# A change to a kernel

A Trainium2 kernel in raw Bass. Each change is traced through the code before it is run; then its result is given, and at the end why.

## The inputs

From the reference program:

~~~python
D_MODEL = 1024
BATCH = 1
SEQ = 256
DEPTH = 1
DEC_BATCH = 8
DEC_SEQ = 4
PAST_LEN = 1024
PAGE_SIZE = 128
ATTN_WIDTH = D_MODEL // 2
SSM_WIDTH = D_MODEL - ATTN_WIDTH
HEAD_DIM = 64
N_HEADS = ATTN_WIDTH // HEAD_DIM
DILATED_GROUPS = ((128, 1), (512, 4), (2048, 16))
MAX_WINDOW = max(w for w, _ in DILATED_GROUPS)
SSM_GROUP = 16
N_SSM_GROUPS = SSM_WIDTH // SSM_GROUP
SSM_STATE = 64
MIX_IN = 3 * ATTN_WIDTH + SSM_WIDTH
N_EXPERTS = 32
TOP_K = 4
D_FF = D_MODEL
SWIGLU_LIMIT = 7.0
SWIGLU_ALPHA = 1.702
MOE_BLOCK = 128
RMS_EPS = 1e-5
NEG_INF = -1e30
kernel_name = "hymba_dilated_s5_moe_step"
~~~

The reference program's inputs, by name, type and shape:

~~~text
x_prompt: float32 [1, 256, 1024]
x_sample: float32 [8, 4, 1024]
cache_k: float32 [1, 8, 1024, 8, 64]
cache_v: float32 [1, 8, 1024, 8, 64]
state_ssm_re: float32 [1, 8, 32, 64]
state_ssm_im: float32 [1, 8, 32, 64]
norm_mix_g: float32 [1, 1024]
w_in: float32 [1, 1024, 2048]
attn_out_norm_g: float32 [1, 512]
ssm_a_re: float32 [1, 32, 64]
ssm_a_im: float32 [1, 32, 64]
ssm_log_dt: float32 [1, 32]
ssm_b_re: float32 [1, 32, 64, 16]
ssm_b_im: float32 [1, 32, 64, 16]
ssm_c_re: float32 [1, 32, 16, 64]
ssm_c_im: float32 [1, 32, 16, 64]
ssm_d: float32 [1, 32, 16]
w_glu: float32 [1, 512, 512]
b_glu: float32 [1, 512]
ssm_out_norm_g: float32 [1, 512]
w_out: float32 [1, 1024, 1024]
norm_ffn_g: float32 [1, 1024]
w_router: float32 [1, 1024, 32]
b_router: float32 [1, 32]
w_moe1: float32 [1, 32, 1024, 2048]
b_moe1: float32 [1, 32, 2048]
w_moe2: float32 [1, 32, 1024, 1024]
b_moe2: float32 [1, 32, 1024]
norm_final_g: float32 [1024]
~~~

## The kernel

This version passes the check below. Parts that the changes do not touch are left out, as marked.

~~~python
from contextlib import ExitStack
import numpy as np
import concourse.bass as bass
from concourse import mybir
F32 = mybir.dt.float32
I32 = mybir.dt.int32
U32 = mybir.dt.uint32
ALU = mybir.AluOpType
ACT = mybir.ActivationFunctionType
AX = mybir.AxisListType.X
P = 128
D = 1024
J = D // P
SEQ, NB, NSEQ = 256, 8, 4
NS = NB * NSEQ
NTOK = SEQ + NS
TILES = [(0, P), (P, P), (SEQ, NS)]
# ... lines 18 to 21 left out
NEXP, TOPK, DFF = 32, 4, 1024
CAP = 32
NQ = D // (P // CAP)
CHUNKS = -(-NTOK // CAP)
NI = 16
HALF = SEQ // 2
EPS = 1e-5
ALPHA, LIMIT = 1.702, 7.0
# ... lines 30 to 37 left out
NPIECE = 12
NSLOT = 20
TURNS = 5
C_ID, C_GM, C_TRI, C_BP, C_BS, C_IOTA, C_QM = 0, 128, 256, 384, 768, 1600, 1984
C_STACK = 2048
C_TIE, C_PLACE, C_COL = 2080, 2112, 2144
C_ALL = 2146
APART = C_ALL - C_BP
FIXED = 2
# ... lines 47 to 51 left out
def constants():
# ... lines 53 to 63 left out
    for half in range(2):
        at = C_BS + 512 + 160 * half
        c[:, at:at + P] = window_bias(qpos - (16 * (r % 32) + r // 32)[None, :])
        s = np.arange(NS)[None, :]
        same = (half * 4 + p // 8 % 4) == s // NSEQ
        c[:, at + P:at + 160] = np.where(same, window_bias(qpos - (PAST + s % NSEQ)), NEG)
    c[:, C_IOTA:C_IOTA + 384] = np.arange(384)
    c[:, C_GM:C_GM + P] = (f // 16) % 2 == p // 64
    k = np.arange(NB * 8)[None, :]
# ... lines 73 to 79 stand in the diff
    return c
def places():
    spread = sorted(range(NEXP - FIXED), key=lambda i: int(format(i + 1, "05b")[::-1], 2))
    rank = list(range(NEXP))
    for r, i in enumerate(spread):
        rank[FIXED + i] = FIXED + r
    return np.array(rank)
def decoder_step(nc, I, O):
    with ExitStack() as ctx:
# ... lines 89 to 108 left out
        ident = con[:, C_ID:C_ID + P]
# ... lines 110 to 113 left out
        stack = con[:, C_STACK:C_STACK + NEXP]
        x = sb("x", [P, 3, D])
        accT = sb("accT", [P, J, NTOK])
# ... lines 117 to 120 left out
        xn = uni[:, 0:3 * D].rearrange("p (t d) -> p t d", t=3)
# ... lines 122 to 124 left out
        def moe_buf(n):
            at[0] += n
            return uni[:, at[0] - n:at[0]]
        sel = moe_buf(3 * CAP).rearrange("p (t s) -> p t s", t=3)
        selg = moe_buf(3 * P).rearrange("p (t q s) -> p t q s", t=3, s=CAP)
        pick = moe_buf(CAP)
        xs = moe_buf(NQ)
# ... lines 132 to 138 stand in the diff
        b1_rows = uni[:, 6464:6464 + 512]
        e_tmp = tmp[:, 0:2048].rearrange("p (a i t) -> p a i t", a=2, i=NI)
        scb = uni[:, 4608:5376].rearrange("p (b n) -> p b n", b=2)
        prb = uni[:, 5376:6144].rearrange("p (b n) -> p b n", b=2)
        ptb = uni[:, 6144:6912].rearrange("p (b n) -> p b n", b=2)
# ... lines 144 to 151 left out
        b2_rows = kvr_flat[0:3 * NEXP, 2048:2048 + D]
        g_last = kvr_flat[:, 2048:2048 + D]
# ... lines 154 to 189 left out
        wr = low_buf(J * NEXP).rearrange("p (j e) -> p j e", j=J)
        vec = sb("vec", [P, 64])
        gmx, dsk, bgl, gat, gss = (vec[:, 0:8], vec[:, 8:12], vec[:, 12:16], vec[:, 16:20], vec[:, 20:24])
        bro = sb("bro", [P, NEXP])
        ones = sb("ones", [P, P])
# ... lines 195 to 198 left out
        lgT = uni[:, 4608:4608 + NTOK]
        kvb = kvg.rearrange("p (b t) -> p b t", b=4)
        st = sb("st", [P, 96])
        gT = sb("gT", [3 * NEXP, P])
        rt_s = routing[:, 0:576].rearrange("p (t k e) -> p t k e", t=3, k=6)
# ... lines 204 to 206 left out
        cnt = sb("cnt", [P, NEXP], I32)
        blk_n = sb("blk_n", [P, NEXP], I32)
        nblk = sb("nblk", [P, 2, NEXP])
        names_o = sb("names_o", [P, NEXP], I32)
        put = oh[0:NEXP, 0, :, :]
        rank = st[0:NEXP, 80:84]
        tie_row, place_row = con[0:NEXP, C_TIE:C_TIE + NEXP], con[0:NEXP, C_PLACE:C_PLACE + NEXP]
        tie_col, name_col = con[0:NEXP, C_COL:C_COL + 1], con[0:NEXP, C_COL + 1:C_COL + 2]
        ps = ctx.enter_context(nc.psum_tensor("ps", [P, 8, 512], F32))
        names = """x con prm win0 win1 wglu wout late gff kload0 kload1 vload0 vload1 vload2 vload3 out ss ms
# ... lines 217 to 226 stand in the diff
        def bc(ap, shape):
            return ap.broadcast_to(shape)
        def keys_to(n):
            rt = n % 5
            return kT4[:, :, P * rt:P * rt + P] if rt < 4 else kT1[:, :, 0:P]
        block = ctx.enter_context(nc.Block())
        def slot(turn, k):
            return slots[(NPIECE * turn + k) % NSLOT]
        def landed(turn, k):
            return s_w[(NPIECE * turn + k) % NSLOT]
# ... lines 237 to 246 left out
        def run_experts(eng, block_of, named=False):
            done = eng.alloc_register()
            eng.reg_mov(done, 0)
            def expert(turn, e, before):
                count = eng.value_load(cnt[0:1, bass.ds(e, 1)], min_val=1, max_val=NTOK)
                name = expert_at(eng, e) if named else None
                with eng.Fori(0, 2 * CAP, CAP) as p:
                    with eng.If(count > p):
                        with eng.Fori(p, 2 * p + CAP, CAP) as o:
                            with eng.If(count > 2 * o - p):
                                with eng.Fori(2 * o - p, 6 * o - 4 * p + CAP, CAP) as c:
                                    with eng.If(count > c):
                                        n = eng.snap(done, min_val=0, max_val=NEXP * CHUNKS)
                                        first = nc.s_assert_within(c, 0, CHUNKS * CAP - CAP, skip_runtime_bounds_check_because="p, o, c of the three loops give 0; 1, 2; 3 to 8 times CAP")
                                        block_of(n, turn, name, before, first)
                                        eng.reg_add(done, done, 1)
            with nc.Fori(0, NEXP // TURNS, engines=[eng.engine], hint_back_edge=eng is nc.tensor) as g:
                for turn in range(TURNS):
# ... lines 265 to 271 stand in the diff
            sp.dma_start(x[0:NS, 2, :], I["x_sample"].rearrange("b t d -> (b t) d")).then_inc(S["x"], 16)
            sp.dma_start(con[:, 0:2 * P], I["con"][:, 0:2 * P]).then_inc(S["con"], 16)
            def small(dst, src):
                sp.dma_start(dst, src).then_inc(S["prm"], 16)
            def late(dst, src):
                sp.dma_start(dst, src).then_inc(S["late"], 16)
            wv = I["w_in"][0].rearrange("(p j) (g n) -> p g j n", j=J, g=4)
            with nc.allow_non_contiguous_dma(reason="parameters of a few hundred words"):
                sp.dma_start(gmx, I["norm_mix_g"][0].rearrange("(p j) -> p j", j=J)).then_inc(S["gmx"], 16)
                small(ld[0:NI, 0:2], I["ssm_log_dt"][0].rearrange("(i g) -> i g", g=2))
# ... lines 282 to 296 left out
            sp.dma_start(con[:, 2 * P:], I["con"][:, 2 * P:]).then_inc(S["con_rest"], 16)
            for g in range(3):
                sp.dma_start(w_in[:, g, :, :], wv[:, g]).then_inc(S["win1"], 16)
            sp.dma_start(w_glu[:, :, :], I["w_glu"][0].rearrange("(j p) n -> p j n", p=P)).then_inc(S["wglu"], 16)
            sp.dma_start(wr[:, :, :], I["w_router"][0].rearrange("(p j) n -> p j n", j=J)).then_inc(S["wglu"], 16)
# ... lines 302 to 324 left out
            sp.dma_start(w_out, I["w_out"][0].rearrange("(j p) n -> p j n", p=P)).then_inc(S["wout"], 16)
# ... lines 326 to 332 left out
            for a, nm in enumerate("kv"):
                sp.dma_start(O[nm + "_p"].rearrange("a b (t p) h e -> p (a b t) (h e)", p=P), kv_rows[:, a, 0:2, :]).then_inc(S["out"], 16)
                sp.dma_start(O[nm + "_s"].rearrange("a b t h e -> (a b t) (h e)"), kv_rows[0:NS, a, 2, :]).then_inc(S["out"], 16)
            sp.wait_ge(S["sto"], 1)
            for r, nm in enumerate(("re_p", "im_p")):
                sp.dma_start(O[nm].rearrange("a b (i g) n -> (a b i) (g n)", g=2), st_out[0:NI, r, :]).then_inc(S["out"], 16)
            for r, nm in enumerate(("re_s", "im_s")):
                sp.dma_start(O[nm].rearrange("a b (i g) n -> (a b i) (g n)", g=2), st_out[:, 2 + r, :]).then_inc(S["out"], 16)
            sp.wait_ge(S["pv"], 2)
            sp.dma_start(g_row, I["norm_ffn_g"].broadcast_to([P, D])).then_inc(S["gff"], 16)
            def fill(n):
                turn, k = divmod(n, NPIECE)
                sp.dma_start(slots[n], piece(turn, k)).then_inc(landed(turn, k), 16)
# ... lines 346 to 349 left out
            for t in range(3):
                sp.dma_start(b2_rows[NEXP * t:NEXP * t + NEXP, :], I["b_moe2"][0]).then_inc(S["b2"], 16)
# ... lines 352 to 356 left out
            sp.wait_ge(S["wo_ps"], 3)
            for q in range(4):
                sp.dma_start(b1_rows[32 * q:32 * q + 32, :].rearrange("p (g n) -> p g n", g=2),
                             I["b_moe1"][0].rearrange("e (g q n) -> e q g n", g=2, q=4)[:, q]).then_inc(S["b2"], 16)
            for n in range(12, 18):
                fill(n)
            sp.wait_ge(S["lgT"], 1)
# ... lines 364 to 376 stand in the diff
            def blocks_ahead(e):
                return sp.value_load(blk_n[0:1, bass.ds(e, 1)], min_val=0, max_val=NEXP * CHUNKS)
            sp.wait_ge(S["blks"], 1)
            with sp.Fori(0, whole // TURNS) as g:
                for turn in range(TURNS):
                    e = g * TURNS + turn
                    ahead = blocks_ahead(e)
                    following = [expert_at(sp, e + 1), expert_at(sp, e + 2)]
                    for k in range(NPIECE):
                        refill(turn, following, k, ahead)
            for turn in range(whole % TURNS + 1):
                e = whole // TURNS * TURNS + turn
                ahead = blocks_ahead(e)
# ... lines 390 to 399 stand in the diff
            def link(ins):
                chain[0] += 1
                ins.then_inc(S["chain_p"], 1)
                pool.wait_ge(S["chain_p"], chain[0])
            tt = pool.tensor_tensor
            pool.memset(rt_s[:, :, :, :], 0.0)
# ... lines 406 to 471 left out
                pool.wait_ge(S["hhi"], i + 1)
                ins = pool.tensor_copy(hf[:, :, i:i + 1], ssm_h[:, b, :, SEQ - 1:SEQ])
            ins.then_inc(S["hfin"], 1)
            pool.wait_ge(S["glu_ps"], 4)
            pool.memset(h[:, 2, :], 0.0).then_inc(S["zero"], 1)
# ... lines 477 to 484 stand in the diff
            chain = [0]
            A = act.activation
            act.wait_ge(S["x"], 32)
            act.wait_ge(S["init"], 1)
            for t, (_, n) in enumerate(TILES):
                ins = A(xn[0:n, t, :], x[0:n, t, :], ACT.Square, accum_out=st[0:n, t:t + 1])
            ins.then_inc(S["ss"], 1)
            act.wait_ge(S["ms"], 1)
            A(st[:, 3:6], st[:, 3:6], ACT.Sqrt).then_inc(S["rt"], 1)
            def features_out(j):
                act.wait_ge(S["xT_ps"], j + 1)
                A(accT[:, j, :], ps[:, 4 + j % 4, 0:NTOK], ACT.Copy, scale=gmx[:, j:j + 1]).then_inc(S["xT_a"], 1)
# ... lines 497 to 508 left out
            for n, c in enumerate([12, 13, 14, 15] + list(range(12))):
                if n == 3:
                    act.wait_ge(S["bT_ps"], 1)
                    A(bT[:, :, :], ps[:, 0:2, :], ACT.Copy).then_inc(S["bT"], 1)
                act.wait_ge(S["proj"], n + 1)
                A(qkvu[:, c, :], ps[:, 4 + n % 2, 0:NTOK], ACT.Copy).then_inc(S["proj_ev"], 1)
                if n == 4:
                    act.wait_ge(S["bus_ps"], 1)
                    A(bus.rearrange("p (k n c) -> p n k c", k=4, n=4), ps[:, 0:4, 0:256].rearrange("p n (k c) -> p n k c", k=4), ACT.Copy).then_inc(S["bus"], 1)
            act.wait_ge(S["proj_ev"], 16)
            A(kT1[:, :, P:P + NS], qkvu[:, 4:8, SEQ:], ACT.Copy).then_inc(S["kown"], 1)
            for n in range(6):
                a, t = divmod(n, 3)
                rows = TILES[t][1]
                act.wait_ge(S["kvr_ps"], n + 1)
                A(kv_rows[0:rows, a, t, :], ps[0:rows, 4 + n % 2, :], ACT.Copy).then_inc(S["kvr"], 1)
            def key_tile(n):
# ... lines 526 to 528 left out
                A(keys_to(n), ps[:, 4 + n % 2, :].rearrange("p (c n) -> p c n", c=4), ACT.Copy).then_inc(S["ktA"], 1)
# ... lines 530 to 533 left out
            def sample_exp(half):
                act.wait_ge(S["nms"], half + 1)
                A(p_s[half], s_s, ACT.Exp, bias=st[:, 73:74], accum_out=st[:, 74:75]).then_inc(S["exs"], 1)
            def prompt_exp(hh):
# ... lines 538 to 540 left out
                A(prb[:, b, P:], scb[:, b, P:], ACT.Exp, bias=st[:, 13 + 2 * b:14 + 2 * b], accum_out=st[:, 17 + 2 * b:18 + 2 * b]).then_inc(S["ex"], 1)
            def prompt_out(hh):
                act.wait_ge(S["pt_ps"], hh + 1)
                A(ptb[:, hh % 2, :], ps[:, 6 + hh % 2, 0:3 * P], ACT.Copy).then_inc(S["pt"], 1)
            def probs_out(half):
# ... lines 546 to 548 left out
                A(p_T[0:NS, 640:768], ps[0:NS, 1, P:2 * P], ACT.Copy).then_inc(S["pts"], 1)
            def rows_of(half):
                act.wait_ge(S["pv"], half + 1)
                A(o_s[half], ps[:, 2, :], ACT.Copy).then_inc(S["o_ev"], 1)
# ... lines 553 to 580 left out
            A(st_out[:, 2:4, :], ps[:, 1, 2 * P:4 * P].rearrange("p (r n) -> p r n", r=2), ACT.Copy).then_inc(S["sto"], 1)
            for b in range(4):
                act.wait_ge(S["glu_ps"], b + 1)
                A(kvb[:, b, :], ps[:, 4 + b, 0:NTOK], ACT.Sigmoid, bias=bgl[:, b:b + 1]).then_inc(S["glu"], 1)
                if b == 0:
                    act.wait_ge(S["aTs"], 4)
                    A(sqa, aT[:, :, :], ACT.Square).then_inc(S["sqA"], 1)
            act.wait_ge(S["ms"], 2)
            A(st[:, 36:42], st[:, 36:42], ACT.Sqrt).then_inc(S["rt"], 1)
            def pairs(bank):
                return ps[:, bank, :].rearrange("p (a n) -> p a n", a=2)
            def early_out(jj):
                act.wait_ge(S["hT_ps"], jj + 1)
                A(accT[:, 2 * jj:2 * jj + 2, 0:P], pairs(jj)[:, :, 0:P], ACT.Copy)
                A(accT[:, 2 * jj:2 * jj + 2, SEQ:], pairs(jj)[:, :, P:P + NS], ACT.Copy).then_inc(S["xT_a"], 1)
            for k, t in enumerate(SERVED):
# ... lines 597 to 600 left out
                act.wait_ge(S["x2"], k + 1)
                b0 = 0 if t == 0 else 6
                A(ps[0:n, b0:b0 + 2, :], x[0:n, t, :].rearrange("p (a n) -> p a n", a=2), ACT.Square, accum_out=st[0:n, 48 + t:49 + t]).then_inc(S["ss3"], 1)
                act.wait_ge(S["ms3"], k + 1)
                A(st[:, 51 + t:52 + t], st[:, 51 + t:52 + t], ACT.Sqrt).then_inc(S["rt3"], 1)
            early_out(2)
            early_out(3)
            act.wait_ge(S["hT_ps"], 5)
            A(accT[:, 0:4, P:2 * P], ps[:, 4, :].rearrange("p (a n) -> p a n", a=4), ACT.Copy).then_inc(S["xT_a"], 1)
            act.wait_ge(S["hT_ps"], 6)
            act.wait_ge(S["hs3"], 1)
            for t, (_, n) in enumerate(TILES):
                ins = A(h[0:n, t, :], h[0:n, t, :], ACT.Copy, scale=st[0:n, 54 + t:55 + t])
            ins.then_inc(S["hs3"], 1)
# ... lines 615 to 635 stand in the diff
        @block.vector
        def _(dve):
            chain = [0]
            def link(ins):
                chain[0] += 1
                ins.then_inc(S["chain_v"], 1)
                dve.wait_ge(S["chain_v"], chain[0])
            tt, ts, stt = dve.tensor_tensor, dve.tensor_scalar, dve.scalar_tensor_tensor
            dve.memset(ones[:, :], 1.0)
            dve.memset(xb[:, :, :], 0.0)
            dve.memset(st[:, :], 1.0).then_inc(S["init"], 1)
            dve.wait_ge(S["ss"], 1)
            ts(st[:, 3:6], st[:, 0:3], 1.0 / D, EPS, ALU.mult, ALU.add).then_inc(S["ms"], 1)
# ... lines 649 to 659 left out
            def features_out(j):
                dve.wait_ge(S["xT_ps"], j + 1)
                ts(accT[:, j, :], ps[:, 4 + j % 4, 0:NTOK], gmx[:, j:j + 1], None, ALU.mult).then_inc(S["xT_d"], 1)
# ... lines 663 to 675 left out
            ts(two, two, PI_IN, -PI_IN, ALU.min, ALU.max).then_inc(S["red"], 1)
# ... lines 677 to 683 left out
            stt(cT[:, 1, :].rearrange("p (b n) -> p b n", b=4), ps[:, 3, :].rearrange("p (b n) -> p b n", b=4), -1.0, gm4, ALU.mult, ALU.mult).then_inc(S["xn"], 1)
# ... lines 685 to 709 left out
            for g in range(2):
                rows = slice(64 * g, 64 * g + 64)
# ... lines 712 to 794 left out
            def sample_normalise(half):
                dve.wait_ge(S["exs"], half + 1)
                link(dve.reciprocal(st[:, 75:76], st[:, 74:75]))
                ts(p_s[half], p_s[half], st[:, 75:76], None, ALU.mult).then_inc(S["pns"], 1)
# ... lines 799 to 843 left out
            for half in range(2):
                for g in range(2):
                    rows = slice(64 * g, 64 * g + 64)
                    dst = aT[rows, :, SEQ + 16 * half:SEQ + 16 * half + 16].rearrange("p c (b t) -> p c b t", t=NSEQ)
                    dve.tensor_copy(dst, sel_o[rows, half, :, :, g, :]).then_inc(S["aTs"], 1)
            dve.wait_ge(S["sqA"], 1)
            dve.wait_ge(S["aTs"], 4)
            tt(aT[:, :, :], aT[:, :, :], bc(gat.unsqueeze(2), [P, 4, NTOK]), ALU.mult).then_inc(S["mixa"], 1)
            dve.tensor_reduce(sums[:, 0, :], sqa.rearrange("p b t -> p t b"), AX, ALU.add)
            for b in range(4):
                dve.wait_ge(S["glu"], b + 1)
                link(tt(sqs[:, b, :], yS[:, b, :], kvb[:, b, :], ALU.mult))
                stt(kvb[:, b, :], yS[:, b, :], gss[:, b:b + 1], kvb[:, b, :], ALU.mult, ALU.mult).then_inc(S["mix"], 1)
            link(tt(sqs, sqs, sqs, ALU.mult))
            dve.tensor_reduce(sums[:, 1, :], sqs.rearrange("p b t -> p t b"), AX, ALU.add).then_inc(S["sq"], 1)
            dve.wait_ge(S["ssq"], 1)
            for t, (_, n) in enumerate(TILES):
                ins = ts(st[0:n, 36 + 2 * t:38 + 2 * t], ps[0:n, 5, 2 * t:2 * t + 2], 1.0 / 512, EPS, ALU.mult, ALU.add)
            ins.then_inc(S["ms"], 1)
            dve.wait_ge(S["rt"], 2)
            link(dve.reciprocal(st[:, 42:48], st[:, 36:42]))
            for k, t in enumerate(SERVED):
                n = TILES[t][1]
                dve.wait_ge(S["wo_ps"], k + 1)
                if t == 2:
# ... lines 869 to 875 left out
                    ins.then_inc(S["x2"], 1)
                else:
                    b0 = 4 * t
                    xv = x[0:n, t, :].rearrange("p (a n) -> p a n", a=2)
                    link(stt(xv, ps[0:n, b0:b0 + 2, :], st[0:n, 42 + 2 * t:43 + 2 * t], xv, ALU.mult, ALU.add))
                    stt(xv, ps[0:n, b0 + 2:b0 + 4, :], st[0:n, 43 + 2 * t:44 + 2 * t], xv, ALU.mult, ALU.add).then_inc(S["x2"], 1)
                if k == 0:
                    dve.wait_ge(S["gff"], 16)
                    dve.wait_ge(S["zero"], 2)
                dve.wait_ge(S["x2"], k + 1)
                tt(h[0:n, t, :], x[0:n, t, :], g_row[0:n, :], ALU.mult).then_inc(S["h"], 1)
                dve.wait_ge(S["ss3"], k + 1)
                ts(st[:, 51 + t:52 + t], st[:, 48 + t:49 + t], 1.0 / D, EPS, ALU.mult, ALU.add).then_inc(S["ms3"], 1)
                dve.wait_ge(S["rt3"], k + 1)
                ins = dve.reciprocal(st[:, 54 + t:55 + t], st[:, 51 + t:52 + t])
            ins.then_inc(S["hs3"], 1)
            dve.wait_ge(S["hs3"], 1)
# ... lines 893 to 904 stand in the diff
            link(ins)
            for t, (_, n) in enumerate(TILES):
                ins = dve.max_index(tidx[0:n, t, :], top[0:n, t, 0:8], lg[0:n, t, :])
            link(ins)
            link(dve.tensor_copy(top[:, :, 16:20], tidx[:, :, 0:4]))
            tt(es, lg, bc(top[:, :, 0:1], [P, 3, NEXP]), ALU.subtract).then_inc(S["rout"], 1)
            o1 = oh
            link(tt(o1, bc(iota[:, 0:NEXP].unsqueeze(1).unsqueeze(1), [P, 3, TOPK, NEXP]), bc(top[:, :, 16:20].unsqueeze(3), [P, 3, TOPK, NEXP]), ALU.is_equal))
            dve.tensor_reduce(masks, o1.rearrange("p t k e -> p t e k"), AX, ALU.add).then_inc(S["mask"], 1)
            dve.wait_ge(S["mask"], 1)
            dve.wait_ge(S["gex"], 1)
            link(tt(es, es, masks, ALU.mult))
            link(dve.tensor_reduce(top[:, :, 24:25], es, AX, ALU.add))
            link(dve.reciprocal(top[:, :, 25:26], top[:, :, 24:25]))
            tt(es, es, bc(top[:, :, 25:26], [P, 3, NEXP]), ALU.mult).then_inc(S["gates"], 1)
            dve.wait_ge(S["gates"], 1)
            def by_expert(table, u, n):
                return table[0:n, :, u].rearrange("p e t -> p t e")
# ... lines 923 to 996 stand in the diff
            pe.wait_ge(S["con"], 16)
            pe.wait_ge(S["xn"], 1)
            def features(j):
                if j >= 4:
                    pe.wait_ge(S["xT_a"] if j % 2 else S["xT_d"], j // 2 - 1)
                for t, (t0, n) in enumerate(TILES):
                    ins = tp(ps[:, 4 + j % 4, t0:t0 + n], xn[0:n, t, j::J], ident[0:n, 0:n])
# ... lines 1004 to 1043 left out
            def bu(i):
                rows = slice(32 * (i % 4), 32 * (i % 4) + 32)
# ... lines 1046 to 1051 left out
            def bu_samples():
                for i in range(NI):
                    rows, blk = slice(32 * (i % 4), 32 * (i % 4) + 32), i // 4
# ... lines 1055 to 1070 left out
            def kv_tokens(n):
                a, t = divmod(n, 3)
                t0, rows = TILES[t]
# ... lines 1074 to 1097 left out
            def scores(b):
# ... lines 1099 to 1107 left out
                for hp in range(4):
                    ins = mm(ps[32 * hp:32 * hp + 32, 1, 0:P + NS], qz[:, hp, b, :], kT1[:, hp, :], start=(b % 4 == 0), stop=(b % 4 == 3),
                             skip_group_check=True)
# ... lines 1111 to 1151 left out
            def prompt_scores(hh):
                b, hp, rows = hh % 2, hh // 2, slice(64 * (hh % 2), 64 * (hh % 2) + 64)
# ... lines 1154 to 1163 left out
            def prompt_values(hh):
                b, hp, rows = hh % 2, hh // 2, slice(64 * (hh % 2), 64 * (hh % 2) + 64)
# ... lines 1166 to 1234 left out
            ins.then_inc(S["wo_ps"], 1)
            def mixed_rows(t, a):
                t0, src = TILES[t][0], (aT, kvb)[a]
# ... lines 1238 to 1249 left out
            ins.then_inc(S["ssq"], 1)
            mixed_rows(0, 1).then_inc(S["wo_ps"], 1)
            pe.wait_ge(S["x2"], 1)
            pe.wait_ge(S["ms"], 2)
            pe.wait_ge(S["ss3"], 1)
            pe.wait_ge(S["glu"], 4)
            mixed_rows(1, 0)
            mixed_rows(1, 1).then_inc(S["wo_ps"], 1)
            pe.wait_ge(S["h"], 2)
            pe.wait_ge(S["ss3"], 2)
            for j in range(J):
                at = 256 * (j % 2)
                tp(ps[:, j // 2, at:at + P], h[:, 0, j::J], ident)
                ins = tp(ps[:, j // 2, at + P:at + P + NS], h[0:NS, 2, j::J], ident[0:NS, 0:NS])
                if j % 2:
                    ins.then_inc(S["hT_ps"], 1)
            pe.wait_ge(S["h"], 3)
            for j in range(J):
                ins = tp(ps[:, 4 + j // 4, P * (j % 4):P * (j % 4) + P], h[:, 1, j::J], ident)
                if j % 4 == 3:
                    ins.then_inc(S["hT_ps"], 1)
            pe.wait_ge(S["xT_a"], 4 + 5)
            pe.wait_ge(S["xT_d"], 4 + 1)
# ... lines 1273 to 1324 stand in the diff
                        ins = mm(hidden(q), xe[:, k % 2, quarter(k // 2)], slot(turn, k)[:, :, NQ * q:NQ * q + NQ], start=False, stop=(k == 7),
                                 skip_group_check=True)
                    return ins
# ... lines 1328 to 1353 stand in the diff
                    if k == 7:
# ... lines 1355 to 1372 stand in the diff
                    ins = second_product(k)
                    if k == NPIECE - 1:
# ... lines 1375 to 1389 stand in the diff
_OUTS = [("y_p", (1, SEQ, D)), ("y_s", (NB, NSEQ, D)), ("k_p", (1, 1, SEQ, H, HD)), ("v_p", (1, 1, SEQ, H, HD)),
         ("re_p", (1, 1, 32, 64)), ("im_p", (1, 1, 32, 64)), ("k_s", (1, NB, NSEQ, H, HD)), ("v_s", (1, NB, NSEQ, H, HD)),
         ("re_s", (1, NB, 32, 64)), ("im_s", (1, NB, 32, 64))]
def kernel(**inputs):
    import numpy as _np
# ... lines 1395 to 1398 left out
    arrays, ins, outs = {}, {}, {}
# ... lines 1400 to 1402 left out
        ins[name] = nc.dram_tensor(f"in_{name}_dram", a.shape, _mybir.dt.from_np(a.dtype), kind="ExternalInput").ap()
# ... lines 1404 to 1408 left out
~~~

## The check

Each version is built for the chip and then run in the instruction-level simulator with its race detector on. The run must end, and the outputs must be finite and agree with the reference within bounds. A version can fail by a data race, a semaphore race, a deadlock, NaN or inf, wrong values, a read of memory that it has not written, or a refusal by the build. The simulator fills memory that was never written with NaN and refuses most reads of bytes that still belong to an earlier tile.

## Change 1, to the kernel above

~~~diff
--- before.py
+++ after.py
@@ -73,7 +73,7 @@
     c[:, C_QM:C_QM + NB * 8] = (k % 8 // 2 == k // 8 % 4) & (k % 2 == p // 64)
     c[:, C_STACK:C_STACK + NEXP] = p % NEXP == np.arange(NEXP)
     e = np.arange(NEXP)
-    tie = np.where(e < FIXED, 1e5 - e, NEXP - 1 - e)
+    tie = np.where(e < FIXED, 1e5 * (FIXED - e), NEXP - 1 - e)
     c[:, C_TIE:C_TIE + NEXP] = tie
     c[0:NEXP, C_COL], c[0:NEXP, C_COL + 1] = tie, e
     c[:, C_PLACE:C_PLACE + NEXP] = places()
@@ -132,7 +132,9 @@
         xe = moe_buf(NQ).rearrange("p (m c) -> p m c", c=P)
         glu_b, sig, lin, mid = (moe_buf(NQ) for _ in range(4))
         mt = moe_buf(NQ).rearrange("p (m c) -> p m c", c=P)
-        y = moe_buf(512)
+        y = moe_buf(NQ)
+        g_quarter = moe_buf(NQ)
+        y_quarter = xs
         selT = moe_buf(3 * P)
         posm = moe_buf(NEXP * 3).rearrange("p (e t) -> p e t", e=NEXP)
         gate = moe_buf(NEXP * 3).rearrange("p (e t) -> p e t", e=NEXP)
@@ -217,10 +219,10 @@
             rt xn dt prmT exps red xT_ps xT_d xT_a proj proj_ev bT_ps bT bu bu_used bus_ps
             hlo g1 hhi yps bus hs ysps yS_ready kvr_ps kvr qbd s_ps nm ex pn pt_ps pt o_ps aT kt_ps ktA ktD kown
             nms exs pns pts_ps pts pv aTs sto_ps sto hfin gel1 gel2 gg glu_ps glu sq sqA ssq mix mixa zero mask lgT lgs
-            wo_ps x2 ss3 ms3 rt3 hs3 h hT_ps lg rout gates posps cntr gT_ps gT b2ps chain_v chain_p
+            wo_ps x2 ss3 ms3 rt3 hs3 h hT_ps lg rout gates posps cntr gT_ps gT chain_v chain_p
             gex ysv b2 etab_p etab_v gmx con_rest sc osel o_ev yfin
-            sel selg pick gath xs xeT_ps xe hid glin sgm swc midr selT_ps selT mt_ps mt out_ps y comb acc
-            w_used w_last init blks""".split()
+            sel selg pick gath xs xeT_ps xe hid glin sgm swc midr selT_ps selT mt_ps mt out_ps y comb
+            w_used init blks""".split()
         S = {n: sem("s_" + n) for n in names}
         s_w = [sem(f"s_w{k}") for k in range(NSLOT)]
         NPRM = 11
@@ -265,7 +267,7 @@
                     expert(turn, g * TURNS + turn, g * (16 * TURNS * NPIECE // NSLOT))
             for turn in range(NEXP % TURNS):
                 expert(turn, NEXP // TURNS * TURNS + turn, 16 * (NEXP // TURNS * TURNS * NPIECE // NSLOT))
-            return eng.snap(done, min_val=0, max_val=NEXP * CHUNKS)
+            return eng.snap(done, min_val=NEXP, max_val=NEXP * CHUNKS)
         @block.sync
         def _(sp):
             sp.dma_start(x[:, 0:2, :], I["x_prompt"][0].rearrange("(t p) d -> p t d", p=P)).then_inc(S["x"], 16)
@@ -364,13 +366,16 @@
             fill(18)
             sp.wait_ge(S["cntr"], 1)
             fill(19)
-            sp.wait_ge(S["comb"], 2)
-            sp.dma_start(g_last, I["norm_final_g"].rearrange("(a d) -> a d", a=1).broadcast_to([P, D])).then_inc(S["gff"], 16)
+            sp.wait_ge(S["comb"], 3)
+            g_final = I["norm_final_g"].rearrange("(a d) -> a d", a=1)
+            sp.dma_start(g_last, g_final.broadcast_to([P, D])).then_inc(S["gff"], 16)
+            for q in range(4):
+                sp.dma_start(g_quarter[32 * q:32 * q + 32, :], g_final[:, NQ * q:NQ * q + NQ].broadcast_to([NS, NQ])).then_inc(S["gff"], 16)
             def refill(turn, following, k, ahead):
                 if k < NPIECE - 1:
                     sp.wait_ge(S["w_used"], ahead * (NPIECE - 1) + (k + 1))
                 else:
-                    sp.wait_ge(S["w_last"], ahead + 1)
+                    sp.wait_ge(S["out_ps"], ahead + 1)
                 later, k2 = divmod(k + NSLOT, NPIECE)
                 sp.dma_start(slot(turn, k), piece(following[later - 1], k2)).then_inc(landed(turn, k), 16)
             whole, rest = divmod(NEXP * NPIECE - NSLOT, NPIECE)
@@ -390,10 +395,13 @@
                 following = [expert_at(sp, e + d) for d in (1, 2) if e + d < NEXP]
                 for k in range(NPIECE if turn < whole % TURNS else rest):
                     refill(turn, following, k, ahead)
+            for t in range(2):
+                sp.wait_ge(S["yfin"], t + 1)
+                sp.dma_start(O["y_p"][0, P * t:P * t + P, :], x[:, t, :]).then_inc(S["out"], 16)
             sp.wait_ge(S["yfin"], 3)
-            sp.dma_start(O["y_p"][0].rearrange("(t p) d -> p t d", p=P), x[:, 0:2, :]).then_inc(S["out"], 16)
-            sp.dma_start(O["y_s"].rearrange("b t d -> (b t) d"), x[0:NS, 2, :]).then_inc(S["out"], 16)
-            sp.wait_ge(S["out"], 16 * 10)
+            for q in range(4):
+                sp.dma_start(O["y_s"].rearrange("b t d -> (b t) d")[:, NQ * q:NQ * q + NQ], y_quarter[32 * q:32 * q + 32, :]).then_inc(S["out"], 16)
+            sp.wait_ge(S["out"], 16 * 14)
         @block.gpsimd
         def _(pool):
             chain = [0]
@@ -477,8 +485,9 @@
             pool.wait_ge(S["ssq"], 1)
             pool.memset(y, 0.0).then_inc(S["y"], 1)
             pool.memset(selT, 0.0).then_inc(S["selT"], 1)
+            pool.memset(selg, 0.0).then_inc(S["selg"], 1)
             pool.memset(posm, -1.0)
-            pool.memset(gate, 0.0)
+            pool.memset(gate, 0.0).then_inc(S["swc"], 1)
             pool.memset(xs, 0.0).then_inc(S["zero"], 1)
         @block.scalar
         def _(act):
@@ -615,21 +624,22 @@
             act.wait_ge(S["rout"], 1)
             A(rt_s[:, :, 2, :], rt_s[:, :, 2, :], ACT.Exp).then_inc(S["gex"], 1)
             act.wait_ge(S["gT_ps"], 1)
-            A(gT[0:2 * NEXP, :], ps[0:2 * NEXP, 4, 0:P], ACT.Copy)
-            A(gT[2 * NEXP:, 0:NS], ps[2 * NEXP:3 * NEXP, 4, 0:NS], ACT.Copy).then_inc(S["gT"], 1)
+            A(gT[0:2 * NEXP, :], ps[0:2 * NEXP, 6, 0:P], ACT.Copy)
+            A(gT[2 * NEXP:, 0:NS], ps[2 * NEXP:3 * NEXP, 6, 0:NS], ACT.Copy).then_inc(S["gT"], 1)
             def act_pass(n, turn, e, before, first):
                 act.wait_ge(S["glin"], n + 1)
                 A(sig, glu_b, ACT.Sigmoid, scale=ALPHA).then_inc(S["sgm"], 1)
                 act.wait_ge(S["selT_ps"], n + 1)
-                A(selT[:, 0:NTOK], ps[:, 5, 0:NTOK], ACT.Copy).then_inc(S["selT"], 1)
+                A(selT, ps[:, 5, 0:3 * P], ACT.Copy).then_inc(S["selT"], 1)
                 act.wait_ge(S["out_ps"], n + 1)
-                A(y[:, 0:256], ps[:, 4, 0:256], ACT.Copy).then_inc(S["w_last"], 1)
-                A(y[:, 256:512], ps[:, 4, 256:512], ACT.Copy).then_inc(S["y"], 1)
+                A(y, ps[:, 7, 0:NQ], ACT.Copy).then_inc(S["y"], 1)
             act.wait_ge(S["cntr"], 1)
             total = run_experts(act, act_pass)
-            for t, (_, n) in enumerate(TILES):
-                act.wait_ge(S["acc"], total * 3 + (t + 4))
-                ins = A(h[0:n, t, :], x[0:n, t, :], ACT.Square, accum_out=st[0:n, 60 + t:61 + t])
+            act.wait_ge(S["comb"], 3 + 1)
+            A(sig, ps[:, 4, 0:NQ], ACT.Square, accum_out=st[:, 62:63]).then_inc(S["ss"], 1)
+            act.wait_ge(S["comb"], 3 + 3)
+            for t in range(2):
+                ins = A(h[:, t, :].rearrange("p (q n) -> p q n", q=4), ps[:, 0:4, NQ * t:NQ * t + NQ], ACT.Square, accum_out=st[:, 60 + t:61 + t])
             ins.then_inc(S["ss"], 1)
             act.wait_ge(S["ms"], 3)
             A(st[:, 63:66], st[:, 63:66], ACT.Sqrt).then_inc(S["rt"], 1)
@@ -893,12 +903,12 @@
             dve.wait_ge(S["hT_ps"], 6)
             dve.tensor_copy(accT[:, 4:8, P:2 * P], ps[:, 5, :].rearrange("p (a n) -> p a n", a=4)).then_inc(S["xT_d"], 1)
             dve.wait_ge(S["lgT"], 1)
-            dve.tensor_copy(lgT, ps[:, 2, 0:NTOK]).then_inc(S["lgs"], 1)
+            dve.tensor_copy(lgT, ps[:, 5, 0:NTOK]).then_inc(S["lgs"], 1)
             dve.wait_ge(S["zero"], 3)
             dve.wait_ge(S["lg"], 1)
             lg, masks, es = rt_s[:, :, 0, :], rt_s[:, :, 1, :], rt_s[:, :, 2, :]
             for t, (_, n) in enumerate(TILES):
-                ins = stt(lg[0:n, t, :], ps[0:n, 0, 32 * t:32 * t + 32], st[0:n, 54 + t:55 + t], bro[0:n, :], ALU.mult, ALU.add)
+                ins = stt(lg[0:n, t, :], ps[0:n, 6, 32 * t:32 * t + 32], st[0:n, 54 + t:55 + t], bro[0:n, :], ALU.mult, ALU.add)
             link(ins)
             for t, (_, n) in enumerate(TILES):
                 ins = dve.max(top[0:n, t, 0:8], lg[0:n, t, :])
@@ -923,74 +933,77 @@
             for u, n in ((slice(0, 2), P), (slice(2, 3), NS)):
                 dve.tensor_copy(by_expert(gate, u, n), es[0:n, u, :])
             dve.wait_ge(S["posps"], 1)
-            link(stt(rt_s[:, :, 3, :], ps[:, 1, 0:96].rearrange("p (t e) -> p t e", t=3), 1.0, masks, ALU.add, ALU.mult))
+            link(stt(rt_s[:, :, 3, :], ps[:, 7, 0:96].rearrange("p (t e) -> p t e", t=3), 1.0, masks, ALU.add, ALU.mult))
             for u, n in ((slice(0, 2), P), (slice(2, 3), NS)):
                 ts(by_expert(posm, u, n), rt_s[0:n, u, 3, :], -1.0, None, ALU.add)
-            stt(put[:, 0, :], ps[0:NEXP, 1, 96:128], float(NEXP), tie_row, ALU.mult, ALU.add)
-            link(stt(rank[:, 0:1], ps[0:NEXP, 1, 128:129], float(NEXP), tie_col, ALU.mult, ALU.add))
+            stt(put[:, 0, :], ps[0:NEXP, 7, 96:128], float(NEXP), tie_row, ALU.mult, ALU.add)
+            link(stt(rank[:, 0:1], ps[0:NEXP, 7, 128:129], float(NEXP), tie_col, ALU.mult, ALU.add))
             link(ts(put[:, 1, :], put[:, 0, :], rank[:, 0:1], None, ALU.is_gt))
             link(dve.tensor_reduce(rank[:, 1:2], put[:, 1, :], AX, ALU.add))
             link(ts(put[:, 1, :], place_row, rank[:, 1:2], None, ALU.is_equal))
             ts(put[:, 2, :], put[:, 1, :], name_col, None, ALU.mult)
-            ts(put[:, 3, :], put[:, 1, :], ps[0:NEXP, 1, 128:129], None, ALU.mult).then_inc(S["gates"], 1)
+            ts(put[:, 3, :], put[:, 1, :], ps[0:NEXP, 7, 128:129], None, ALU.mult).then_inc(S["gates"], 1)
             dve.wait_ge(S["gT_ps"], 2)
-            dve.tensor_copy(names_o[:, :], ps[:, 1, 192:224])
-            ts(cnt[:, :], ps[:, 1, 224:256], 1.0, None, ALU.max).then_inc(S["cntr"], 1)
-            link(ts(nblk[:, 0, :], ps[:, 1, 224:256], 1.0, (CAP - 1) / 2, ALU.max, ALU.add))
+            dve.tensor_copy(names_o[:, :], ps[:, 7, 192:224])
+            ts(cnt[:, :], ps[:, 7, 224:256], 1.0, None, ALU.max).then_inc(S["cntr"], 1)
+            link(ts(nblk[:, 0, :], ps[:, 7, 224:256], 1.0, (CAP - 1) / 2, ALU.max, ALU.add))
             link(ts(nblk[:, 0, :], nblk[:, 0, :], 1.0 / CAP, ROUND, ALU.mult, ALU.add))
             link(ts(nblk[:, 0, :], nblk[:, 0, :], -ROUND, None, ALU.add))
             link(dve.tensor_tensor_scan(nblk[:, 1, :], ones[:, 0:NEXP], nblk[:, 0, :], 0.0, ALU.mult, ALU.add))
             ts(blk_n[:, :], nblk[:, 1, :], -1.0, None, ALU.add).then_inc(S["blks"], 1)
-            def rows(t):
-                return x[0:TILES[t][1], t, :].rearrange("p (a n) -> p a n", a=2)
-            dve.wait_ge(S["b2ps"], 1)
-            tt(rows(0), rows(0), ps[:, 4:6, :], ALU.add).then_inc(S["acc"], 1)
-            def add_back(count, t):
-                dve.wait_ge(S["comb"], count)
-                b0 = 0 if t == 2 else 6
-                tt(rows(t), rows(t), ps[0:TILES[t][1], b0:b0 + 2, :], ALU.add).then_inc(S["acc"], 1)
+            for table in (gate, posm):
+                for q in range(1, 4):
+                    ins = dve.tensor_copy(table[32 * q:32 * q + 32, :, 2], table[0:NS, :, 2])
+            link(ins)
+            def gating(n):
+                dve.wait_ge(S["hid"], n)
+                ts(glu_b, ps[:, 5, 0:NQ], LIMIT, None, ALU.min).then_inc(S["glin"], 1)
+                ts(lin, ps[:, 5, NQ:2 * NQ], LIMIT, -LIMIT, ALU.min, ALU.max).then_inc(S["swc"], 1)
+                dve.wait_ge(S["glin"], n)
+                dve.wait_ge(S["swc"], n * 2)
+                stt(lin, lin, 1.0, glu_b, ALU.add, ALU.mult).then_inc(S["swc"], 1)
+                dve.wait_ge(S["swc"], n * 2 + 1)
+                dve.wait_ge(S["sgm"], n)
+                tt(mid, lin, sig, ALU.mult).then_inc(S["midr"], 1)
+                dve.wait_ge(S["mt_ps"], n)
+                dve.tensor_copy(mt, ps[:, 7, 0:NQ].rearrange("p (m c) -> p m c", c=P)).then_inc(S["mt"], 1)
             def dve_pass(n, turn, e, before, first):
                 ib = bc(iota[:, bass.ds(first, CAP)].unsqueeze(1), [P, 3, CAP])
                 pb = bc(posm[:, bass.ds(e, 1), :].rearrange("p e t -> p (e t)").unsqueeze(2), [P, 3, CAP])
+                dve.wait_ge(S["selg"], n + 1)
                 tt(sel, ib, pb, ALU.is_equal).then_inc(S["sel"], 1)
+                with dve.If(n > 0):
+                    gating(n)
                 dve.tensor_copy(pick, bc(stack[:, bass.ds(e, 1)], [P, CAP])).then_inc(S["pick"], 1)
-                add_back(n * 3 + 1, 1)
-                add_back(n * 3 + 2, 2)
                 dve.wait_ge(S["gath"], n + 1)
-                dve.tensor_copy(xs, ps[:, 2, 0:NQ]).then_inc(S["xs"], 1)
+                dve.tensor_copy(xs, ps[:, 6, 0:NQ]).then_inc(S["xs"], 1)
+                dve.wait_ge(S["xeT_ps"], n + 1)
+                dve.tensor_copy(xe, ps[:, 6, NQ:2 * NQ].rearrange("p (m c) -> p m c", c=P)).then_inc(S["xe"], 1)
                 dve.wait_ge(S["sel"], n + 1)
                 gb = bc(gate[:, bass.ds(e, 1), :].rearrange("p e t -> p (e t)").unsqueeze(2), [P, 3, CAP])
                 for q in range(P // CAP):
-                    ins = tt(selg[:, :, q, :], sel, gb, ALU.mult)
+                    rows = slice(CAP * q, CAP * q + CAP)
+                    tt(selg[:, 0:2, q, :], sel[:, 0:2, :], gb[:, 0:2, :], ALU.mult)
+                    ins = tt(selg[rows, 2, q, :], sel[rows, 2, :], gb[rows, 2, :], ALU.mult)
                 ins.then_inc(S["selg"], 1)
-                dve.wait_ge(S["xeT_ps"], n + 1)
-                dve.tensor_copy(xe, ps[:, 3, 0:NQ].rearrange("p (m c) -> p m c", c=P)).then_inc(S["xe"], 1)
-                add_back(n * 3 + 3, 0)
-                dve.wait_ge(S["hid"], n + 1)
-                ts(glu_b, ps[:, 2, 0:NQ], LIMIT, None, ALU.min).then_inc(S["glin"], 1)
-                ts(lin, ps[:, 2, NQ:2 * NQ], LIMIT, -LIMIT, ALU.min, ALU.max).then_inc(S["swc"], 1)
-                dve.wait_ge(S["glin"], n + 1)
-                dve.wait_ge(S["swc"], n * 2 + 1)
-                stt(lin, lin, 1.0, glu_b, ALU.add, ALU.mult).then_inc(S["swc"], 1)
-                dve.wait_ge(S["swc"], n * 2 + 2)
-                dve.wait_ge(S["sgm"], n + 1)
-                tt(mid, lin, sig, ALU.mult).then_inc(S["midr"], 1)
-                dve.wait_ge(S["mt_ps"], n + 1)
-                dve.tensor_copy(mt, ps[:, 3, 0:NQ].rearrange("p (m c) -> p m c", c=P)).then_inc(S["mt"], 1)
             dve.wait_ge(S["cntr"], 1)
             total = run_experts(dve, dve_pass, named=True)
-            add_back(total * 3 + 1, 1)
-            add_back(total * 3 + 2, 2)
-            for t in range(3):
-                add_back(total * 3 + (3 + t), t)
-            dve.wait_ge(S["ss"], 2)
-            ts(st[:, 63:66], st[:, 60:63], 1.0 / D, EPS, ALU.mult, ALU.add).then_inc(S["ms"], 1)
+            dve.memset(st[:, 90:91], 0.0).then_inc(S["sel"], 1)
+            gating(total)
+            dve.memset(st[:, 91:92], 0.0).then_inc(S["pick"], 1)
+            dve.memset(st[:, 92:93], 0.0).then_inc(S["xs"], 1)
+            dve.wait_ge(S["ss"], 3)
+            ts(st[:, 63:65], st[:, 60:62], 1.0 / D, EPS, ALU.mult, ALU.add)
+            dve.wait_ge(S["ssq"], 2)
+            ts(st[:, 65:66], ps[:, 5, 0:1], 1.0 / D, EPS, ALU.mult, ALU.add).then_inc(S["ms"], 1)
             dve.wait_ge(S["rt"], 3)
-            dve.wait_ge(S["gff"], 32)
+            dve.wait_ge(S["gff"], 16 * 6)
             dve.reciprocal(st[:, 66:69], st[:, 63:66]).then_inc(S["ms"], 1)
             dve.wait_ge(S["ms"], 4)
-            for t, (_, n) in enumerate(TILES):
-                stt(x[0:n, t, :], x[0:n, t, :], st[0:n, 66 + t:67 + t], g_last[0:n, :], ALU.mult, ALU.mult).then_inc(S["yfin"], 1)
+            for t in range(2):
+                by_quarter = lambda rows: rows.rearrange("p (q n) -> p q n", q=4)
+                stt(by_quarter(x[:, t, :]), ps[:, 0:4, NQ * t:NQ * t + NQ], st[:, 66 + t:67 + t], by_quarter(g_last), ALU.mult, ALU.mult).then_inc(S["yfin"], 1)
+            stt(y_quarter, ps[:, 4, 0:NQ], st[:, 68:69], g_quarter, ALU.mult, ALU.mult).then_inc(S["yfin"], 1)
         @block.tensor
         def _(pe):
             mm, tp = pe.matmul, pe.transpose
@@ -1273,52 +1286,76 @@
             for k in range(2):
                 for q in range(4):
                     j = 4 * k + q
-                    ins = mm(ps[32 * q:32 * q + 32, 2, 0:NTOK], wr[:, j, :], accT[:, j, :], start=(k == 0), stop=(k == 1), skip_group_check=True)
+                    ins = mm(ps[32 * q:32 * q + 32, 5, 0:NTOK], wr[:, j, :], accT[:, j, :], start=(k == 0), stop=(k == 1), skip_group_check=True)
             ins.then_inc(S["lgT"], 1)
             pe.wait_ge(S["lgs"], 1)
             for t, (t0, n) in enumerate(TILES):
-                ins = mm(ps[0:n, 0, 32 * t:32 * t + 32], lgT[:, t0:t0 + n], stack, start=True, stop=True)
+                ins = mm(ps[0:n, 6, 32 * t:32 * t + 32], lgT[:, t0:t0 + n], stack, start=True, stop=True)
             ins.then_inc(S["lg"], 1)
+            def residual(q):
+                mm(ps[:, q, :].rearrange("p (t n) -> p t n", t=2), ident, x[:, 0:2, NQ * q:NQ * q + NQ], start=True, stop=True, skip_group_check=True)
+                mm(ps[32 * q:32 * q + 32, 4, 0:NQ], ident[0:NS, 0:NS], x[0:NS, 2, NQ * q:NQ * q + NQ], start=True, stop=True, skip_group_check=True)
+            residual(0)
+            residual(1)
             pe.wait_ge(S["mask"], 1)
             for t, (t0, n) in enumerate(TILES):
                 for u in range(t + 1):
                     m = TILES[u][1]
                     w = tri[0:m, 0:n] if u == t else ones[0:m, 0:n]
-                    mm(ps[0:n, 1, 32 * t:32 * t + 32], w, rt_s[0:m, u, 1, :], start=(u == 0), stop=(u == t))
+                    mm(ps[0:n, 7, 32 * t:32 * t + 32], w, rt_s[0:m, u, 1, :], start=(u == 0), stop=(u == t))
             for u in range(3):
                 m = TILES[u][1]
-                ins = mm(ps[:, 1, 96:128], ones[0:m, :], rt_s[0:m, u, 1, :], start=(u == 0), stop=(u == 2))
+                ins = mm(ps[:, 7, 96:128], ones[0:m, :], rt_s[0:m, u, 1, :], start=(u == 0), stop=(u == 2))
             for u in range(3):
                 m = TILES[u][1]
-                ins = mm(ps[0:NEXP, 1, 128:129], rt_s[0:m, u, 1, :], ones[0:m, 0:1], start=(u == 0), stop=(u == 2))
+                ins = mm(ps[0:NEXP, 7, 128:129], rt_s[0:m, u, 1, :], ones[0:m, 0:1], start=(u == 0), stop=(u == 2))
             ins.then_inc(S["posps"], 1)
+            residual(2)
+            residual(3)
             pe.wait_ge(S["gates"], 1)
             for t, (t0, n) in enumerate(TILES):
-                ins = mm(ps[NEXP * t:NEXP * t + NEXP, 4, 0:n], rt_s[0:n, t, 2, :], ident[0:n, 0:n], start=True, stop=True)
+                ins = mm(ps[NEXP * t:NEXP * t + NEXP, 6, 0:n], rt_s[0:n, t, 2, :], ident[0:n, 0:n], start=True, stop=True)
             ins.then_inc(S["gT_ps"], 1)
             pe.wait_ge(S["gates"], 2)
-            mm(ps[:, 1, 192:256], ones[0:NEXP, :], put[:, 2:4, :], start=True, stop=True).then_inc(S["gT_ps"], 1)
+            mm(ps[:, 7, 192:256], ones[0:NEXP, :], put[:, 2:4, :], start=True, stop=True).then_inc(S["gT_ps"], 1)
             pe.wait_ge(S["gT"], 1)
             pe.wait_ge(S["b2"], 16 * 7)
-            pe.wait_ge(S["blks"], 1)
-            for c in range(2):
-                for t, b0 in ((0, 4), (1, 6), (2, 0)):
-                    e0, n = NEXP * t, TILES[t][1]
-                    ins = mm(ps[0:n, b0 + c, :], gT[e0:e0 + NEXP, 0:n], b2_rows[e0:e0 + NEXP, 512 * c:512 * c + 512], start=True, stop=True)
-                    if c == 1:
-                        ins.then_inc(S["comb" if t else "b2ps"], 1)
+            for t in (0, 2, 1):
+                e0, n = NEXP * t, TILES[t][1]
+                if t == 1:
+                    pe.wait_ge(S["comb"], 2)
+                for q in range(4):
+                    out = ps[:, q, NQ * t:NQ * t + NQ] if t < 2 else ps[32 * q:32 * q + 32, 4, 0:NQ]
+                    ins = mm(out, gT[e0:e0 + NEXP, 0:n], b2_rows[e0:e0 + NEXP, NQ * q:NQ * q + NQ], start=False, stop=True, skip_group_check=True)
+                ins.then_inc(S["comb"], 1)
             pe.wait_ge(S["cntr"], 1)
             def quarter(q):
                 return slice(CAP * q, CAP * q + CAP)
             def sum_back(t):
-                b0 = 0 if t == 2 else 6
-                for c in range(2):
-                    rows = slice(64 * c, 64 * c + 64)
-                    ins = mm(ps[:, b0 + c, :], selT[rows, P * t:P * t + P], y[rows, :], start=True, stop=True)
-                ins.then_inc(S["comb"], 1)
+                if t == 2:
+                    return mm(ps[:, 4, 0:NQ], selT[:, 2 * P:], y, start=False, stop=True, skip_group_check=True)
+                for q in range(4):
+                    ins = mm(ps[:, q, NQ * t:NQ * t + NQ], selT[quarter(q), P * t:P * t + P], y[quarter(q), :], start=False, stop=True, skip_group_check=True)
+                return ins
+            def hidden(q):
+                return ps[quarter(q), 5, :].rearrange("p (g n) -> p g n", g=2)
+            def gather(n):
+                pe.wait_ge(S["sel"], n + 1)
+                for t in range(3):
+                    for q in range(4):
+                        ins = mm(ps[quarter(q), 6, 0:NQ], sel[:, t, :], h[:, t, NQ * q:NQ * q + NQ], start=(t == 0), stop=(t == 2), skip_group_check=True)
+                ins.then_inc(S["gath"], 1)
+            def gathered_columns(n):
+                pe.wait_ge(S["pick"], n + 1)
+                pe.wait_ge(S["selT"], n + 1)
+                pe.wait_ge(S["xs"], n + 1)
+                for m in range(2):
+                    ins = tp(ps[:, 6, NQ + P * m:NQ + P * m + P], xs[:, m::2], ident)
+                ins.then_inc(S["xeT_ps"], 1)
+            def first_bias():
+                for q in range(4):
+                    mm(hidden(q), pick[quarter(q), :], b1_rows[quarter(q), :].rearrange("p (g n) -> p g n", g=2), start=True, stop=False, skip_group_check=True)
             def pe_pass(n, turn, e, before, first):
-                def hidden(q):
-                    return ps[quarter(q), 2, :].rearrange("p (g n) -> p g n", g=2)
                 def first_product(k):
                     pe.wait_ge(landed(turn, k), before + loads(turn, k))
                     for q in range(4):
@@ -1328,26 +1365,10 @@
                 def second_product(k):
                     pe.wait_ge(landed(turn, k), before + loads(turn, k))
                     for m in range(2):
-                        for c in range(2):
-                            ins = mm(ps[quarter(2 * c + m), 4, :], mt[:, m, quarter(k - 8)], slot(turn, k)[:, m, 512 * c:512 * c + 512], start=(k == 8), stop=(k == 11),
-                                     skip_group_check=True)
+                        for q in range(4):
+                            ins = mm(ps[quarter(q), 7, 0:NQ], mt[:, m, quarter(k - 8)], slot(turn, k)[:, m, NQ * q:NQ * q + NQ],
+                                     start=(k == 8 and m == 0), stop=(k == 11 and m == 1), skip_group_check=True)
                     return ins
-                pe.wait_ge(S["sel"], n + 1)
-                for t in range(3):
-                    for q in range(4):
-                        ins = mm(ps[quarter(q), 2, 0:NQ], sel[:, t, :], h[:, t, NQ * q:NQ * q + NQ], start=(t == 0), stop=(t == 2), skip_group_check=True)
-                ins.then_inc(S["gath"], 1)
-                pe.wait_ge(S["y"], n + 1)
-                pe.wait_ge(S["selT"], n + 1)
-                pe.wait_ge(S["acc"], n * 3 + 2)
-                sum_back(0)
-                pe.wait_ge(S["pick"], n + 1)
-                pe.wait_ge(S["xs"], n + 1)
-                for m in range(2):
-                    ins = tp(ps[:, 3, P * m:P * m + P], xs[:, m::2], ident)
-                ins.then_inc(S["xeT_ps"], 1)
-                for q in range(4):
-                    mm(hidden(q), pick[quarter(q), :], b1_rows[quarter(q), :].rearrange("p (g n) -> p g n", g=2), start=True, stop=False, skip_group_check=True)
                 pe.wait_ge(S["xe"], n + 1)
                 for k in range(8):
                     ins = first_product(k)
@@ -1355,18 +1376,18 @@
                         ins.then_inc(S["hid"], 1)
                     else:
                         ins.then_inc(S["w_used"], 1)
-                pe.wait_ge(S["acc"], n * 3 + 4)
-                sum_back(1)
-                sum_back(2)
+                pe.wait_ge(S["y"], n + 1)
+                sum_back(0)
+                sum_back(1).then_inc(S["w_used"], 1)
+                gather(n + 1)
                 pe.wait_ge(S["midr"], n + 1)
                 for m in range(2):
-                    ins = tp(ps[:, 3, P * m:P * m + P], mid[:, m::2], ident)
+                    ins = tp(ps[:, 7, P * m:P * m + P], mid[:, m::2], ident)
                 ins.then_inc(S["mt_ps"], 1)
-                pe.wait_ge(S["selg"], n + 1)
+                sum_back(2)
+                pe.wait_ge(S["selg"], n + 2)
                 for t in range(3):
                     ins = tp(ps[:, 5, P * t:P * t + P], selg[:, t, :, :].rearrange("p q s -> p (q s)"), ident)
-                    if t == 0:
-                        ins.then_inc(S["w_used"], 1)
                 ins.then_inc(S["selT_ps"], 1)
                 pe.wait_ge(S["mt"], n + 1)
                 for k in range(8, NPIECE):
@@ -1375,15 +1396,22 @@
                         ins.then_inc(S["out_ps"], 1)
                     else:
                         ins.then_inc(S["w_used"], 1)
+                gathered_columns(n + 1)
+                first_bias()
             pe.wait_ge(S["hs3"], 2)
+            gather(0)
+            gathered_columns(0)
+            first_bias()
             total = run_experts(pe, pe_pass)
             pe.wait_ge(S["y"], total + 1)
             pe.wait_ge(S["selT"], total + 1)
-            pe.wait_ge(S["acc"], total * 3 + 2)
-            sum_back(0)
-            pe.wait_ge(S["acc"], total * 3 + 4)
-            sum_back(1)
-            sum_back(2)
+            sum_back(2).then_inc(S["comb"], 1)
+            sum_back(0).then_inc(S["comb"], 1)
+            sum_back(1).then_inc(S["comb"], 1)
+            pe.wait_ge(S["ss"], 2)
+            for q in range(4):
+                ins = mm(ps[quarter(q), 5, 0:1], stack, st[:, 62:63], start=True, stop=True)
+            ins.then_inc(S["ssq"], 1)
 _INS = """x_prompt x_sample cache_k cache_v state_ssm_re state_ssm_im norm_mix_g w_in attn_out_norm_g
     ssm_a_re ssm_a_im ssm_log_dt ssm_b_re ssm_b_im ssm_c_re ssm_c_im ssm_d w_glu b_glu ssm_out_norm_g
     w_out norm_ffn_g w_router b_router w_moe1 b_moe1 w_moe2 b_moe2 norm_final_g""".split()
~~~

### Trace

1. Hunks in order.
- `tie`: experts 0 and 1 get 2e5 and 1e5.
- `y` shrinks to NQ=256; new `g_quarter`; `y_quarter = xs`.
- Semaphores `b2ps`, `acc`, `w_last` removed; `snap` minimum becomes NEXP.
- SP: `comb` wait 3, four `g_quarter` loads on `gff`, last refill waits on `out_ps`, seven... counted in step 8; split output stores.
- Pool: `memset(selg)` increments `selg`; `memset(gate)` increments `swc`.
- ACT: `gT` from bank 6; `selT` full 384 columns of bank 5; `y` from bank 7; final squares from banks 4 and 0:4.
- DVE: router banks 2/0/1 become 5/6/7; `gate`/`posm` sample column replicated; `gating` deferred one pass; final norm read from PSUM.
- PE: residual and `b2` accumulate in banks 0-4; gather in bank 6, hidden in bank 5, `mt` and second product in bank 7; gather is pipelined one pass ahead.

2. Semaphore counts per pass n.
- `w_used`: 7 (first product) + 1 (`sum_back(1)`) + 3 = 11 = NPIECE-1. Slot k=7 is released by the 8th increment, which follows k=7 in matmul order.
- `swc`: pool 1, then 2 per `gating`; `gating(1)` waits 2 then 3, consistent.
- `selg`: pool 1, DVE pass n makes n+2; PE waits `n + 2`.
- `sel`, `pick`, `xs`: DVE pass n makes n+1, the three trailing memsets give total+1 for the extra `gather` and `gathered_columns`.
- `comb`: 3 before the loop, 4, 5, 6 after; ACT waits 4 and 6.

3. Does the loop deadlock? PE `gather(0)` needs `sel` 1; DVE pass 0 needs `selg` 1 (pool) and gives it. `gathered_columns(0)` needs `pick` 1, `selT` 1 (pool), `xs` 1. PE pass 0 needs `xe` 1, gives `hid` 1, waits `y` 1 (pool), then `gather(1)` needs `sel` 2. DVE pass 1 waits `selg` 2, given by its own pass 0, writes `sel` before `gating(1)`. `gating(1)` gives `midr` 1, waits `mt_ps` 1, which PE gives after `gather(1)`. ACT pass 0 gives `selT` 2 after `selT_ps` 1, before `gathered_columns(1)` needs it. The last pass uses the memset increments. No cycle.

4. `sel` rewritten in pass n+1: PE's read `gather(n)` finished before `gath` n+1, which DVE waited in pass n; its own `selg` read is covered by `dve.wait_ge(S["selg"], n + 1)`. `selg` rewritten in pass n+1 after `xeT_ps` n+2, which follows PE's transposes of pass n in queue order. `pick` rewritten after `gating`'s `hid` wait, which follows `first_bias`. These close.

5. Bank 5 in the loop. `first_bias` for pass n+1 writes it after `selT` n+2, so ACT's read is done. The `selg` transposes follow `midr` n+1, after DVE's two reads. Bank 6: `gather(n+1)` follows `xe` n+1; the `xs` transposes follow `xs` n+2. Both banks are ordered.

6. Bank 7 in the loop, now shared by `mid` transposes and the second product. Transposes in pass n follow `pe.wait_ge(S["y"], n + 1)`, ACT's read of pass n-1. The second product follows `mt` n+1. ACT reads after `out_ps`. In pass 0 the last router reads of bank 7 (`nblk`) precede `sel` 1 on DVE's queue, and `midr` 1 comes later still. Ordered.

7. Bank 7 in the router. Does `mm(ps[:, 7, 192:256], ...)` collide with DVE? It waits `gates` 2, attached to the last DVE read `ps[0:NEXP, 7, 128:129]`; same structure as bank 1 before. Accumulation bits: each group finishes before the next `start=True`. The `residual` calls touch only banks 0-4.

8. SP stores: 4 kv + 4 state + 2 + 4 = 14, matching `16 * 14`. `gff`: 16 + 16 + 64 = 96 = `16 * 6`. DVE's earlier `gff` 16 wait lies before `comb` 3. `g_last` overlaps `b2_rows` and is loaded after `comb` 3, the last `b2` matmul. `g_quarter` lies in `uni`: offsets sel 96, selg 384, pick 32, xs 256, xe 256, four times 256, mt 256, y 256, g_quarter 256, selT 384, posm 96, gate 96: same total as before, since 512 became 256+256. The start of `at` is in left-out lines. What previously lived under these bytes was finished before pool's `memset(y)`, which covered the same range; that memset now covers only `y`, and the DMA is far later.

9. `residual(q)` banks: does it overwrite transposes still being read? Banks 0-3 and 4 were read by ACT (`xT_a` 9) and bank 5 by DVE (`xT_d` 5); PE waits both before the `lgT` matmuls into bank 5. Bank 6 was written by ACT's `Square` for tiles 1 and 2; PE waited `ss3` 2 only, and the third `ss3`... `hT_ps` transposes wait `h` 3, not `ss3` 3. But ACT's `xT_a` increments from `early_out(2)` onward follow that Square on ACT's FIFO, and DVE's `hs3` chain passes `ss3` 3 before `xT_d` 5. Closed by `xT_d`. Reads of `x` follow `h` 3, after `x2`.

10. Written bits. Bank q: `start=True` over all 512 columns sets every bit; `b2` and `sum_back` add. Bank 4: each quadrant q cleared and set separately, columns 0:256. The Trainium skill page PSUM states the zero region is bank by written quadrant, so the four groups are independent. Accumulation is right.

11. Row tiles into one bank. The Trainium skill page PSUM warns that two row tiles writing one bank and quadrant collide. `sum_back(0)` writes bank q from row tile q: separate banks; `sum_back(1)` repeats the same row tile per bank. `b2`: t=0 row tile 0 into banks 0-3; t=2 row tile 64 into bank 4; t=1 row tile 32 into banks 0-3 after `comb` 2. Bank 4 earlier: `residual(3)` row tile 0, quadrant 3, separated by waits on `gates`, `gT`; those DVE and ACT steps depend on `gT_ps`, which follows it. Then `first_bias` bank 5: row q into quadrant q, distinct. `sum_back(0)` after `b2` t=1 is separated by `gath`/`xe`. K=128 versus K=32 writes to banks 0-3: `residual` then `b2`, also separated.

12. Values. `y` rows are (q, slot), columns quarter q. `selT` columns 256:384 transpose `selg[:,2]`, block-diagonal: token replicated per quadrant, off-diagonal zero from the pool memset. Output row (q, token) gets quarter q, matching the residual layout. Replicating `posm` makes `sel[:,2]` nonzero on rows 32-127; `h[:, 2, :]` there was zeroed by pool and only `0:n` rewritten, so gather adds zero. The copies from partition 0 to 32q are single-input, 32 partitions. `gating` in pass n precedes; `sum_back` in pass n uses `selT` and `y` of pass n-1 (zero in pass 0). `sum_back(2)` reads `selT` before `selT_ps`, and `y` before `out_ps`. Final sums: `stack` matmul adds the four quarters per token, replicated per quadrant; bank 5 free since the extra `first_bias` is PE's own.

13. Tail. `ss`: 1, 2, 3; `ssq` 2. ACT writes `sig` after `comb` 4, following `midr`. ACT reads bank 4 at `comb` 4 while PE writes banks 0-3: disjoint. DVE's PSUM reads follow `rt` 3. `y_quarter` overwrites `xs`, read by the extra transposes, ordered through `ssq` 2. `st[:, 63:65]` precedes the `ms` increment on one queue. ACT writing `h` follows `comb` 6, after the last gather. The replicate copies read `posm`, `gate` after several `link` calls.

14. The unfinished store count in step 1 is settled by step 8. No certain fault was found. The riskiest accesses are row-tiled writes into banks 0-3, closed by `pe.wait_ge(S["comb"], 2)`, and `gating` inside `dve.If`, whose counts agree. A race remains the likeliest failure; a pass is forecast.

Verdict before the run: it passes the check (chance of passing: 66 in 100).

### Result

The version passed the check. It also gave the right result on a Trainium2 chip.

## Why change 1 passed

A near version failed with a data race:

~~~text
PsumBankConflict: PSUM bank conflict (core 0): Activation READ(ps) and the earlier PE WRITE(ps) both use PSUM bank 0, partitions 0-31, and nothing orders them: the earlier instruction is PE instruction #5743 and engine Activation is only synchronized with PE instructions through #5742.
Prior Instruction I-6490 :  PE Matmult out=[dt.float32@ps_set+256:[[4096, 128], [1, 256]]] in=[dt.float32@uni_set+5376:[[9440, 32], [1, 256]], dt.float32@uni_set+6016:[[9440, 32], [1, 128]]] start_tensor_calc=False stop_tensor_calc=True tile_size=(32, 128) tile_position=(0, 0) 
[cut]
~~~

From that version to this one (the hunks that bear on the fault; 3 others are left out):

~~~diff
--- before.py
+++ after.py
@@ -638,6 +638,6 @@
             act.wait_ge(S["comb"], 3 + 1)
             A(sig, ps[:, 4, 0:NQ], ACT.Square, accum_out=st[:, 62:63]).then_inc(S["ss"], 1)
+            act.wait_ge(S["comb"], 3 + 3)
             for t in range(2):
-                act.wait_ge(S["comb"], 3 + 2 + t)
                 ins = A(h[:, t, :].rearrange("p (q n) -> p q n", q=4), ps[:, 0:4, NQ * t:NQ * t + NQ], ACT.Square, accum_out=st[:, 60 + t:61 + t])
             ins.then_inc(S["ss"], 1)
~~~

The tightest place is the end of the loop. Banks 0-3 hold both prompt tiles: tile t sits in columns `NQ * t:NQ * t + NQ` of each bank. After the loop `comb` goes from 3 to 4 (`sum_back(2)`), 5 (`sum_back(0)`) and 6 (`sum_back(1)`).

The near version waited `3 + 2 + t`, so ACT squared tile 0 at 5 while `sum_back(1)` could still write columns 256:512 of the same banks. The message shows an Activation read of bank 0 against a PE matmul to `ps_set+256`, `tile_position=(0, 0)`, `start_tensor_calc=False`. PE #5743 lies one past the synchronized #5742, which fits the first matmul (q=0) of `sum_back(1)`.

The rule comes from the Trainium skill page PSUM, and the message agrees: two engines on one bank and quadrant collide even at disjoint columns. This version waits `act.wait_ge(S["comb"], 3 + 3)` before both squares. That increment sits on the last matmul of `sum_back(1)`, and that page says matmuls complete in program order. The earlier read at `3 + 1` is safe: it touches bank 4, while PE then writes banks 0-3.

The trace in hindsight. Steps 2 and 13 came nearest: they counted `comb` as 4, 5, 6 and placed ACT's waits at 4 and 6. Step 13 tied 6 only to the write of `h`, never to ACT's reads of banks 0-3 against `sum_back(1)`, the access the near version broke. Step 14 therefore named other lines as riskiest.

Step 9 is true but incomplete in "`Square` for tiles 1 and 2; PE waited `ss3` 2 only" because it treats bank 6 alone: that Square writes `b0:b0 + 2`, banks 6 and 7. The `xT_a` and `xT_d` waits close both. Step 8 rested on left-out lines for the start of `at`. Step 11 is false in "those DVE and ACT steps depend on `gT_ps`": both `gates` increments come before DVE's wait on `gT_ps`, and only ACT's `gT` increment separates `residual(3)` from the `b2` matmuls. Step 13 is false in "DVE's PSUM reads follow `rt` 3": the read of `ps[:, 5, 0:1]` comes before that wait and is ordered by `dve.wait_ge(S["ssq"], 2)`. The simulator run found no race at `dve.If` or the row-tiled writes.

To carry over. When a change packs two accumulators into different columns of the same PSUM banks and quadrants, check that each ACT or DVE read of either one waits for the last PE write to them that does not itself wait for the read, not only for the write to its own columns.
